# A change to a kernel

A Trainium2 kernel in raw Bass. Each change is traced through the code before it is run; then its result is given, and at the end why.

## The inputs

From the reference program:

~~~python
D_MODEL = 1024
BATCH = 1
SEQ = 256
DEPTH = 2
N_A_LAYERS = DEPTH // 2
N_B_LAYERS = DEPTH - N_A_LAYERS
A_HEADS = 8
A_DK = 128
A_DV = 128
A_KEY_W = A_HEADS * A_DK
A_VAL_W = A_HEADS * A_DV
A_CONV_CH = 2 * A_KEY_W + A_VAL_W
A_IN_W = A_CONV_CH + A_VAL_W + 2 * A_HEADS
CONV_W = 4
CHUNK = 64
B_HEADS = 8
B_DH = 128
B_W = B_HEADS * B_DH
MOBA_BLOCK = 256
MOBA_TOPK = 3
Q_SUB = 32
N_BUCKETS = 32
MAX_DIST = 2048
EPS = 1e-6
N_MIXERS = 2
RET_HEADS = 4
RET_QK_DIM = D_MODEL // RET_HEADS
RET_V_DIM = 2 * D_MODEL // RET_HEADS
RET_QK_WIDTH = RET_HEADS * RET_QK_DIM
RET_WIDTH = RET_HEADS * RET_V_DIM
ROPE_BASE = 10000.0
ATT_HEADS = 16
ATT_HEAD_DIM = 2 * D_MODEL // ATT_HEADS
ATT_WIDTH = ATT_HEADS * ATT_HEAD_DIM
LEFT_CHUNKS = 8
BAND = (LEFT_CHUNKS + 1) * CHUNK
MAX_REL = 2 * CHUNK
N_RET_LAYERS = (DEPTH + 1) // 2
N_ATT_LAYERS = DEPTH // 2
_drawn_inputs = setup_inputs
def setup_inputs(seed=0):
    out = dict(first_inputs(seed))
    for name, value in second_inputs(seed + 1).items():
        if name != "x":
            out[name + "_2"] = value
    return out
def setup_inputs(seed=0):
    import zlib
    import numpy as np
    out = dict(_drawn_inputs(seed))
    spreads = {}
    factors = {'a_norm_g': 4.999,
     'a_out_norm_g': 8.0,
     'kv_norm_g': 8.0,
     'b_norm_g': 8.0,
     'rel_bias': 2.736,
     'final_norm_g': 4.723,
     'att_q_g_2': 7.877,
     'att_k_g_2': 7.725}
    for name, (base, spread) in spreads.items():
        noise = np.random.default_rng([zlib.crc32(name.encode()), seed]).standard_normal(out[name].shape)
        drawn = base * np.exp(spread * noise) if base else spread * noise
        out[name] = jnp.asarray(drawn.astype(out[name].dtype))
    for name, factor in factors.items():
        out[name] = (out[name] * factor).astype(out[name].dtype)
    return out
~~~

## The kernel

This version passes the check below. Parts that the changes do not touch are left out, as marked.

~~~python
import numpy as np
import concourse.bass as bass
from concourse import mybir
from contextlib import ExitStack
P = 128
S = 256
D = 1024
KT = D // P
HEADS = 8
DH = 128
EPS = 1e-6
F32 = mybir.dt.float32
F32R = mybir.dt.float32r
I32 = mybir.dt.int32
# ... lines 15 to 19 left out
COLS = {}
_at = 0
for _name, _n in (("a_norm", 8), ("kv_norm", 8), ("b_norm", 8), ("final_norm", 8), ("norm2", 16), ("ret_gn", 16),
                  ("att_q", 1), ("att_k", 1), ("a_out", 1), ("conv", 96), ("cond", 8), ("ada_b", 48), ("rows", 2),
                  ("inv_freq", 1)):
    COLS[_name] = _at
    _at += _n
N_COLS = _at
C_IDENT, C_CAUSAL, C_STRICT, C_ONEHOT, N_CONST = 0, 128, 256, 384, 640
LEVELS = 7
# ... lines 30 to 36 stand in the diff
        return [job]
    if job < JOB_D:
        return [JOB_OUT_C + 2 * (job - JOB_OUT_C) + h for h in range(2)]
# ... lines 40 to 45 stand in the diff
    if JOB_B <= c < JOB_OUT_B:
        return c + (0, 1, -1, 0)[(c - JOB_B) % 4]
    return c
def two_blocks(nc, x_in, wts, ada_w, cols_in, const_in, lmask_in, w_ab, rel_b, rel_d, dtab, pos, out,
               scr_b, scr_d):
    ctx = ExitStack()
    with ctx:
        def sb(name, shape, dt=F32):
            return ctx.enter_context(nc.sbuf_tensor(name, shape, dt))
        def sem(name):
            return ctx.enter_context(nc.semaphore(name))
# ... lines 57 to 59 left out
        hhi = sb("hhi", [P, KT, S], F32R)
        hlo = sb("hlo", [P, KT, S], F32R)
# ... lines 62 to 64 left out
        ohi = sb("ohi", [P, 16, S], F32R)
        olo = sb("olo", [P, 16, S], F32R)
        x = sb("x", [P, KT, S])
        ring = sb("ada_ring", [P, 2, KT, 128])
        cols = sb("columns", [P, N_COLS])
        cst = sb("cst", [P, N_CONST])
        ones = sb("ones", [P, P])
# ... lines 72 to 74 left out
        mod = sb("mod", [P, 48])
        gsc = sb("gsc", [P, 16])
        gfin = sb("gfin", [P, 8])
        sil = sb("sil", [P, KT])
# ... lines 79 to 84 left out
        def A(at, *shape, parts=P):
            n = int(np.prod(shape))
            v = ar[0:parts, at:at + n]
            if len(shape) == 2:
                v = v.rearrange("p (a b) -> p a b", a=shape[0])
            if len(shape) == 3:
                v = v.rearrange("p (a b c) -> p a b c", a=shape[0], b=shape[1])
            return v
# ... lines 93 to 111 left out
        qsq = E(6144, 8, S)
        vn0, vn1, st = A(12288, 8, P), A(13312, 8, P), A(14336, 8, P)
# ... lines 114 to 120 stand in the diff
        ecol = sb("ecol", [P, 8])
        gq = sb("gq", [P, KT])[:, :]
        bias_at = 0
        hf, xsq = A(6144, 8, S), A(8192, 8, S)
# ... lines 125 to 130 left out
        pt = A(17152, 2, 384)
        of = A(8192, 2, S)
        sm = A(17920, 4, 4)
        cost, sint = A(3072, S), A(3328, S)
# ... lines 135 to 143 stand in the diff
        rcol = sb("rcol", [16, 1])
        fd = early[0:16, 0:512]
        ps = [ctx.enter_context(nc.psum_tensor(f"ps{i}", [P, 512], F32)) for i in range(8)]
        pj = [ps[0], ps[1]]
        ssb = ps[2]
        def slot(k):
            return ps[6 + k % 2], turn_free[k % 2], k // 2
# ... lines 151 to 157 stand in the diff
        def slot_of_values(i):
            return turn_order.index(f"values{i}")
        def slot_of_mod(i):
            return turn_order.index(f"mod{i}")
# ... lines 162 to 178 left out
        pos_in_sem = sem("pos_in")
# ... lines 180 to 194 left out
        h_ok_sem = sem("h_ok")
        dve_own_sem = sem("dve_own")
# ... lines 197 to 201 left out
        conv_ok_sem = sem("conv_ok")
# ... lines 203 to 238 left out
        o_sq_sem = sem("o_sq")
        o_split_sem = sem("o_split")
# ... lines 241 to 247 stand in the diff
        mask_ok_sem = sem("mask_ok")
        bias_ps_sem = sem("bias_ps")
        bias_sb_sem = sem("bias_sb")
        scr_out_sem = sem("scr_out")
        bias_ok_sem = sem("bias_ok")
# ... lines 253 to 257 left out
        pT_v_sem = sem("pT_v")
# ... lines 259 to 265 left out
        ce_sem = sem("ce")
        boot_sem = sem("boot")
# ... lines 268 to 274 stand in the diff
        def _(sp):
            sp.dma_start(x[:, 0:4, :], x_in[:, 0:4, :]).then_inc(x_in_sem, 16)
            sp.dma_start(x[:, 4:8, :], x_in[:, 4:8, :]).then_inc(x_in_sem, 16)
            sp.dma_start(cols[:, :], cols_in).then_inc(cols_in_sem, 16)
            for c in range(N_CHUNKS):
                if c >= RAW:
                    sp.wait_ge(lo_ok_sem, max(2 * (c - RAW) + 2, 0))
                sp.dma_start(raw[:, c % RAW, :, :].rearrange("p a b -> p (a b)"), wts[laid_at(c)]).then_inc(raw_in[c % RAW], 16)
                if c == 0:
                    sp.dma_start(cst[:, :], const_in).then_inc(const_in_sem, 16)
# ... lines 285 to 297 stand in the diff
                sp.wait_ge(bank_free[J % 2], J // 2 - 5)
                sp.dma_start(out[:, 2 * n:2 * n + 2, :], x[:, 2 * n:2 * n + 2, :]).then_inc(out_ok_sem, 16)
            sp.wait_ge(out_ok_sem, 64)
        @block.gpsimd
        def _(pool):
            pool.memset(ones[:, :], 1.0).then_inc(ones_ok_sem, 1)
# ... lines 304 to 310 left out
            for lv in range(LEVELS):
                pool.tensor_copy(lmask[:, lv, :].rearrange("p (a b) -> p a b", a=4),
                                 mask_in[:, 64 * lv:64 * lv + 64].unsqueeze(1).to_broadcast([P, 4, 64])).then_inc(mask_ok_sem, 1)
# ... lines 314 to 352 stand in the diff
            pool.tensor_scalar(ang, ang, col("inv_freq"), None, ALU.mult).then_inc(rope_in_sem, 1)
            pool.wait_ge(rope_in_sem, 2)
            pool.tensor_scalar(tr1, ang, float(1.0 / (2 * np.pi)), 12582912.0, ALU.mult, ALU.add).then_inc(rope_in_sem, 1)
            pool.wait_ge(rope_in_sem, 3)
            pool.tensor_scalar(tr1, tr1, 12582912.0, None, ALU.subtract).then_inc(rope_in_sem, 1)
# ... lines 358 to 361 left out
            for n, cc in enumerate((c1, c2, c3)):
                pool.wait_ge(rope_in_sem, 4 + 2 * n)
                pool.tensor_scalar(tr2, tr1, cc, None, ALU.mult).then_inc(rope_in_sem, 1)
                pool.wait_ge(rope_in_sem, 5 + 2 * n)
                pool.tensor_tensor(ang, ang, tr2, ALU.subtract).then_inc(rope_in_sem, 1)
            pool.wait_ge(rope_in_sem, 10)
            lim = 3.1415925
            pool.tensor_scalar(tr1, ang, lim, -lim, ALU.min, ALU.max).then_inc(fin_rope_sem, 1)
            pool.tensor_scalar(ang, ang, float(np.pi / 2), None, ALU.add).then_inc(rope_in_sem, 1)
            pool.wait_ge(rope_in_sem, 11)
            pool.tensor_scalar(tr2, ang, float(np.pi), -two_pi, ALU.is_gt, ALU.mult).then_inc(rope_in_sem, 1)
            pool.wait_ge(rope_in_sem, 12)
# ... lines 374 to 382 stand in the diff
                pool.dma_start(bias_d[a:a + 32, :, 0:256], bass.AP(scr_d.tensor, 127 - a, [[16 * 512 - 1, 32], [512, 16], [1, 256]])).then_inc(bias_ok_sem, 16)
                pool.dma_start(bias_d[a:a + 32, :, 256:384], bass.AP(scr_d.tensor, 255 - a, [[16 * 512 - 1, 32], [512, 16], [1, 128]])).then_inc(bias_ok_sem, 16)
# ... lines 385 to 392 stand in the diff
            def mm(o, l, r, start, stop, skip=True):
                return pe.matmul(o, l, r, start=start, stop=stop, skip_group_check=skip)
            def bank_empty(J):
                if J < 14:
                    pe.wait_ge(conv_ok_sem, max(J - 1, 0))
                else:
                    pe.wait_ge(bank_free[J % 2], max(J // 2 - 6, 0))
            def job(J, form, hi, lo, ready=None, split=None, at={}, heads=2):
                bank = v2(pj[J % 2])
                bank_empty(J)
                cs = chunks_of(J)
                for n, c in enumerate(cs):
                    for half in range(2):
                        unit = 2 * c + half
                        pe.wait_ge(lo_ok_sem, unit + 1)
                        for kk in range(4):
# ... lines 409 to 412 left out
                            if split is not None and kx % heads == 0:
                                pe.wait_ge(o_split_sem, split + kx // heads + 1)
                            if ready is not None and n == 0:
                                pe.wait_ge(h_ok_sem, ready + k + 1)
# ... lines 417 to 426 left out
            def sums(src, n, width, cnt_sem, cnt):
                pe.wait_ge(ss_read_sem, own_ss[0])
                for t in range(n):
                    if cnt_sem is not None:
                        pe.wait_ge(cnt_sem, cnt(t))
# ... lines 432 to 442 stand in the diff
            def key_sums(i):
# ... lines 444 to 449 left out
            for i in range(4):
                job(2 * i, "T", hhi, hlo, ready=0 if i == 0 else None)
                if i == 0:
# ... lines 453 to 457 left out
                    mm(ps[4][0:8, 0:S], A(8192, 8, parts=32), onehot, True, True).then_inc(bias_ps_sem, 1)
# ... lines 459 to 533 left out
            def taken(k):
                b, free, n = slot(k)
                pe.wait_ge(free, n)
                return b
            for lv in range(1, LEVELS):
# ... lines 539 to 552 left out
                if lv in (1, 3, 4, 5):
                    i = (1, 3, 4, 5).index(lv)
                    pe.wait_ge(silu_ok_sem, 9 + i)
                    b = taken(slot_of_values(i))
                    for hh in range(2):
                        for c in range(2):
# ... lines 559 to 568 stand in the diff
                    pe.wait_ge(xc_ok_sem, 4 * (lv - 1) + g + 1)
                    k = slot_of_level(lv, g)
                    pe.wait_ge(slot(k)[1], slot(k)[2] + 1)
# ... lines 572 to 600 left out
            for p in range(5):
                if p < 4:
# ... lines 603 to 612 left out
                    mm(taken(k)[:, :], ones[:, :], qsq[:, 2 * p:2 * p + 2, :], True, False)
                if p:
                    pe.wait_ge(qk_sq_sem, p)
# ... lines 616 to 623 stand in the diff
                q_ready()
                pe.wait_ge(t_soft_sem, 2 * (soft0 + i))
                for hh in range(2):
                    mm(ps[3 + hh][:, 0:256], qn[:, hh, P:S], kn[:, hh, :], True, False)
                    m = mm(ps[3 + hh][:, 256:384], qn[:, hh, 0:P], kn[:, hh, 0:P], False, True)
                    m.then_inc(s_ok_sem, 1)
            def attend(J0, pairs, soft0, o0, h_q, h_kv, normed, ready, extra):
                def turn(i):
                    pe.wait_ge(p_soft_sem, soft0 + i + 1)
# ... lines 633 to 640 stand in the diff
                            m = pe.transpose(turned_bank(hh, soft0)[:, a * P:a * P + P], ts[:, hh, c0:c0 + P], ident)
                        m.then_inc(pT_ok_sem, 1)
                def mix(i):
                    pe.wait_ge(pT_v_sem, 2 * (soft0 + i) + 2)
                    Jv = J0 + 4 * i + 3
                    pe.wait_ge(bank_free[Jv % 2], Jv // 2 - 5)
                    pe.wait_ge(o_split_sem, o0 + i)
# ... lines 648 to 654 left out
                for i in range(pairs):
# ... lines 656 to 673 left out
                    if normed:
                        scores(i, soft0, lambda: pe.wait_ge(qk_ok_sem, 2 * i + 2))
                    else:
# ... lines 677 to 694 stand in the diff
                    pe.wait_ge(bank_free[Jv % 2], Jv // 2 - 5)
                pe.wait_ge(sd_ok_sem, h + 1)
                pe.wait_ge(o_split_sem, 8 + h)
                for t in range(4):
# ... lines 699 to 701 left out
                    m = mm(b[:, c0 + P:c0 + S], vs[:, 1, t * P:t * P + P], sd[:, 256:384], False, t % 2 == 1)
                m.then_inc(o_ok_sem, 1)
            def sums_c(h):
                sums(lambda t: sq4[:, t, :], 4, S, o_sq_sem, lambda t: h + 1)
# ... lines 706 to 715 stand in the diff
                    sums(lambda t: xsq[:, 6 + t, :], 2, S, m1_add_sem, lambda t: 2)
                pe.wait_ge(rope_ok_sem, 2 * h + 2)
                pe.wait_ge(sd_ok_sem, h)
                for kt in range(2):
                    mm(ps[5][:, 0:256], kn[:, kt, 0:P], qn[:, kt, :], kt == 0, False)
# ... lines 721 to 741 stand in the diff
                else:
                    job(J, "T", ohi, olo)
        @block.scalar
        def _(act):
# ... lines 746 to 761 left out
            def bank(J):
# ... lines 763 to 878 left out
            for lv in range(1, LEVELS):
                J = 9 + lv
                for g in range(4):
                    b, free, n = slot(slot_of_level(lv, g))
# ... lines 883 to 904 left out
            def out_norm(p):
                p2 = slice(2 * (p % 2), 2 * (p % 2) + 2)
                b, free, n = slot(slot_of_sum(p))
# ... lines 908 to 921 left out
            def attend(J0, pairs, soft0, v0, normed):
# ... lines 923 to 1011 left out
            for h in range(5):
# ... lines 1013 to 1040 left out
                if h < 4:
                    for k in range(2):
# ... lines 1043 to 1045 left out
                        act.activation(vs[:, :, 256 * k:256 * k + 256], bank(J + 4 + k), ACT.Copy).then_inc(bank_free[(J + k) % 2], 1)
# ... lines 1047 to 1054 left out
        def _(dve):
            steps = [0]
            def own(ins):
                steps[0] += 1
                ins.then_inc(dve_own_sem, 1)
            rs_n = [0]
# ... lines 1061 to 1066 stand in the diff
                    dve.tensor_tensor(wlo[:, unit % UNITS, :, :], raw[:, c % RAW, 4 * half:4 * half + 4, :],
                                      whi[:, unit % UNITS, :, :].bitcast(F32), ALU.subtract).then_inc(lo_ok_sem, 1)
# ... lines 1069 to 1073 left out
            def bank(J):
# ... lines 1075 to 1080 left out
            def prepare(prep, gain, shift, f, rs, hi, lo, between=None, after=3):
                def lo_part(t):
                    dve.wait_ge(hh_ok_sem, 8 * prep + t + 1)
                    if shift is None:
                        dve.tensor_tensor(lo[:, t, :], f[:, t, :], hi[:, t, :].bitcast(F32), ALU.subtract).then_inc(h_ok_sem, 1)
                    else:
                        dve.scalar_tensor_tensor(out=lo[:, t, :], in0=f[:, t, :], scalar=shift(t), in1=hi[:, t, :].bitcast(F32), op0=ALU.add, op1=ALU.subtract).then_inc(h_ok_sem, 1)
                dve.wait_ge(h_ok_sem, 8 * prep)
                for t in range(KT):
                    dve.scalar_tensor_tensor(out=f[:, t, :], in0=x[:, t, :], scalar=gain(t), in1=rs, op0=ALU.mult, op1=ALU.mult).then_inc(hf_ok_sem, 1)
# ... lines 1091 to 1095 left out
            def split_o(src, tile, n):
                dve.wait_ge(dve_own_sem, steps[0])
                r = slice(tile, tile + n)
                own(dve.tensor_copy(ohi[:, r, :], src))
                dve.wait_ge(dve_own_sem, steps[0])
                return dve.tensor_tensor(olo[:, r, :], src, ohi[:, r, :].bitcast(F32), ALU.subtract)
            dve.wait_ge(cols_in_sem, 16)
            for t in range(2):
                dve.wait_ge(xsq_ok_sem, 2 * t + 2)
                dve.tensor_tensor(xsq_a[:, 4 * t:4 * t + 2, :], xsq_a[:, 4 * t:4 * t + 2, :], xsq_a[:, 4 * t + 2:4 * t + 4, :], ALU.add).then_inc(sq_ok_sem, 1)
# ... lines 1106 to 1108 left out
            def conv(J):
# ... lines 1110 to 1112 left out
                for j in (2, 1, 0):
                    c0 = 3 - j
                    for t in range(2):
                        tile = 8 * k + 2 * i + t
                        if j < 2:
                            dve.wait_ge(dve_own_sem, steps[0] - (1 if j or t == 0 else 0))
                        m = dve.scalar_tensor_tensor(out=dst[:, t, c0:S], in0=bank(J)[:, t, 0:S - c0], scalar=col("conv", 4 * tile + j), in1=dst[:, t, c0:S], op0=ALU.mult, op1=ALU.add)
# ... lines 1120 to 1134 stand in the diff
                for c in range(2):
                    for hh in range(2):
                        k = 8 * c + 2 * i + hh
                        m = dve.tensor_scalar(vr[:, 4 * i + 2 * c + hh, :], b[:, (2 * c + hh) * P:(2 * c + hh) * P + P], hc[:, 4, k:k + 1], None, ALU.mult)
                m.then_inc(free, 1)
            dve.wait_ge(ones_ok_sem, 6)
            for J in range(8):
                low(J + 1)
                conv(J)
                if J == 0:
                    dve.wait_ge(ab_ok_sem, 1)
                    own(dve.tensor_scalar(rt16[:, 0, :], ps[3][0:16, 0:S], cols[0:16, COLS["rows"]:COLS["rows"] + 1], None, ALU.add))
                    dve.wait_ge(dve_own_sem, steps[0])
                    dve.scalar_tensor_tensor(out=rt16[:, 1, :], in0=rt16[:, 0, :], scalar=-1.0, in1=rt16[:, 0, :], op0=ALU.mult, op1=ALU.max).then_inc(rows_ok_sem, 1)
                    dve.wait_ge(bias_ps_sem, 1)
                    dve.tensor_copy(fb[0:8, 0:S], ps[4][0:8, 0:S]).then_inc(bias_sb_sem, 1)
                if J == 2:
                    dve.wait_ge(rowsv_sem, 2)
                    own(dve.scalar_tensor_tensor(out=rt16[:, 2, :], in0=rt16[:, 0, :], scalar=0.0, in1=rt16[:, 1, :], op0=ALU.max, op1=ALU.add))
                    dve.wait_ge(dve_own_sem, steps[0])
                    dve.tensor_tensor(r16[:, 1, :], rt16[:, 0, :], rt16[:, 2, :], ALU.subtract)
                    own(dve.tensor_scalar(rt16[:, 1, :], rt16[:, 2, :], rcol[:, 0:1], -1.0, ALU.mult, ALU.mult))
                    dve.wait_ge(dve_own_sem, steps[0])
# ... lines 1158 to 1172 left out
            def pair_matrices(p):
# ... lines 1174 to 1181 left out
                dve.tensor_tensor(qkd[:, b4, :], v2(bq, P), ee[p % 2], ALU.mult).then_inc(nt_ok_sem, 1)
# ... lines 1183 to 1190 left out
            dve.wait_ge(mask_ok_sem, LEVELS)
# ... lines 1192 to 1203 left out
            for k in range(2):
                b, free, n = slot(k)
                dve.wait_ge(kT_ok_sem, k + 1)
# ... lines 1207 to 1224 stand in the diff
            low(16)
            for p in range(4):
# ... lines 1227 to 1236 left out
            dve.wait_ge(scr_out_sem, 32)
            for i in range(4):
                p2 = slice(2 * (i % 2), 2 * (i % 2) + 2)
                dve.wait_ge(ors_ok_sem, i + 1)
                dve.wait_ge(o_split_sem, i)
                own(dve.scalar_tensor_tensor(out=oof[:, :, :], in0=v2(ps[2 + i]), scalar=col("a_out"), in1=ors[:, p2, :], op0=ALU.mult, op1=ALU.mult))
                dve.wait_ge(dve_own_sem, steps[0])
                if i == 3:
                    dve.wait_ge(bank_free[1], 2)
                own(dve.tensor_tensor(oof[:, :, :], oof[:, :, :], zt[:, 2 * i:2 * i + 2, :], ALU.mult))
                split_o(oof[:, :, :], 2 * i, 2).then_inc(o_split_sem, 1)
            def add_x(J0, gate=None, before_last=None):
                for n in range(4):
# ... lines 1250 to 1257 stand in the diff
                    sums_done(J)
                    if gate is None:
                        dve.tensor_tensor(x[:, 2 * n:2 * n + 2, :], bank(J), x[:, 2 * n:2 * n + 2, :], ALU.add).then_inc(bank_free[J % 2], 1)
                    else:
                        for t in range(2):
# ... lines 1263 to 1269 stand in the diff
                        dve.wait_ge(s_ok_sem, 2 * si + hh + 1)
                        dve.wait_ge(pT_ok_sem, max(2 * si + hh - 1, 0))
                        own_ts = dve.scalar_tensor_tensor(out=ts[:, hh, :], in0=ps[3 + hh][:, 0:384], scalar=DH ** -0.5, in1=bias[:, 2 * i + hh, :], op0=ALU.mult, op1=ALU.add)
# ... lines 1273 to 1277 left out
                def scale_p(i):
                    for hh in range(2):
                        dve.wait_ge(e_soft_sem, 2 * (soft0 + i) + hh + 1)
                        dve.wait_ge(p_soft_sem, soft0 + i)
                        own(dve.reciprocal(sm[:, 2, 2 * hh:2 * hh + 2], sm[:, 1, 2 * hh:2 * hh + 2]))
                        dve.wait_ge(dve_own_sem, steps[0])
# ... lines 1284 to 1286 left out
                def finish(i):
                    dve.wait_ge(o_ok_sem, soft_o + i + 1)
                    dve.wait_ge(o_split_sem, soft_o + i)
                    Jz = J0 + 4 * i + (2 if normed else 1)
                    dve.wait_ge(bank_free[Jz % 2], Jz // 2 - 5)
                    own(dve.tensor_tensor(of[:, :, :], v2(ps[6]), zs[:, 2 * (i % 2):2 * (i % 2) + 2, :], ALU.mult))
                    split_o(of[:, :, :], 2 * i, 2).then_inc(o_split_sem, 1)
                soft_o = 4 if not normed else 12
                for i in range(pairs):
# ... lines 1296 to 1301 stand in the diff
                        lows(J + 1)
                    lows(J + 2)
                    if normed:
                        next_rs()
                        dve.wait_ge(s_ok_sem, 2 * (soft0 + i))
                        dve.scalar_tensor_tensor(out=qn[:, :, :], in0=qraw[:, :, :], scalar=col("att_q"), in1=rsb[:, 0:2, :], op0=ALU.mult, op1=ALU.mult).then_inc(qk_ok_sem, 1)
                    lows(J + 3)
                    if normed:
                        next_rs()
# ... lines 1311 to 1325 stand in the diff
                dve.wait_ge(hh_ok_sem, 8 * prep + t + 1)
                dve.scalar_tensor_tensor(out=lo[:, t, :], in0=hf[:, t, :], scalar=col(gain, t), in1=hi[:, t, :].bitcast(F32), op0=ALU.mult, op1=ALU.subtract).then_inc(h_ok_sem, 1)
            for n in range(4):
                dve.tensor_tensor(hf[:, 2 * n:2 * n + 2, :], x[:, 2 * n:2 * n + 2, :], wide(rsb[:, 0, :], 2), ALU.mult).then_inc(hf_ok_sem, 1)
                if n:
                    for t in (2 * n - 2, 2 * n - 1):
                        lo_of(1, t, "b_norm", ohi[:, 8:16, :], olo[:, 8:16, :])
            for t in (6, 7):
                lo_of(1, t, "b_norm", ohi[:, 8:16, :], olo[:, 8:16, :])
            for t in range(KT):
# ... lines 1336 to 1347 stand in the diff
            add_x(JOB_OUT_B, before_last=gains_of_c)
            low(JOB_C + 1)
            next_rs()
            prepare(3, lambda t: gfin[:, t:t + 1], lambda t: mod[:, t:t + 1], hf, rsb[:, 1, :], hhi, hlo)
# ... lines 1352 to 1355 left out
            def finish_c(h):
                next_rs()
                dve.wait_ge(o_split_sem, 8 + h)
                for b in range(2):
                    if b:
                        dve.wait_ge(dve_own_sem, steps[0])
                    own(dve.tensor_tensor(of[:, :, :], v2(ps[3 + b]), wide(rsb[:, 0, :], 2), ALU.mult))
                    dve.wait_ge(dve_own_sem, steps[0])
# ... lines 1364 to 1369 left out
                m.then_inc(o_split_sem, 1)
            for h in range(4):
                J = JOB_C + 6 * h
                for k, to in enumerate((qn, kn)):
# ... lines 1374 to 1383 left out
                    dve.tensor_tensor(to[:, 1, :], rt2[:, 0, :], rt1[:, 1, :], ALU.add).then_inc(rope_ok_sem, 1)
                if h == 0:
                    for n in range(2):
                        dve.wait_ge(m1_sq_sem, 4)
                        dve.wait_ge(m1_add_sem, n)
                        if n == 0:
                            dve.tensor_tensor(xsq[:, 4:8, :], xsq[:, 0:4, :], xsq[:, 4:8, :], ALU.add).then_inc(m1_add_sem, 1)
                        else:
                            dve.tensor_tensor(xsq[:, 6:8, :], xsq[:, 4:6, :], xsq[:, 6:8, :], ALU.add).then_inc(m1_add_sem, 1)
# ... lines 1393 to 1401 left out
                dve.tensor_tensor(sd, ps[5][:, 0:384], dmat[:, h, :], ALU.mult).then_inc(sd_ok_sem, 1)
# ... lines 1403 to 1406 left out
                    final_x(4 * h - 2)
                    final_x(4 * h - 1)
# ... lines 1409 to 1417 stand in the diff
            next_rs()
# ... lines 1419 to 1426 stand in the diff
    cst = np.zeros((P, N_CONST), np.float32)
    cst[:, C_IDENT:C_IDENT + P] = np.eye(P)
# ... lines 1429 to 1438 left out
    for lv in range(LEVELS):
# ... lines 1440 to 1452 left out
def laid_out(z):
# ... lines 1454 to 1485 left out
    ada = []
# ... lines 1487 to 1496 left out
    cols = np.concatenate([down(z["a_norm_g"][0]), down(z["kv_norm_g"]), down(z["b_norm_g"][0]), down(z["final_norm_g"]),
# ... lines 1498 to 1513 left out
def kernel(**inputs):
# ... lines 1515 to 1519 left out
    aps = [nc.dram_tensor(k, v.shape, mybir.dt.from_np(v.dtype), kind="ExternalInput").ap() for k, v in arrays.items()]
    out = nc.dram_tensor("out_t", (P, KT, S), F32, kind="ExternalOutput").ap()
    scr_b = nc.dram_tensor("bias_rows_b", (P, 8, 512), F32, kind="Internal").ap()
    scr_d = nc.dram_tensor("bias_rows_d", (P, 16, 512), F32, kind="Internal").ap()
    x_in, wts, ada_w, cols_in, const_in, lmask_in, w_ab, rel_b, rel_d, dtab, pos = aps
# ... lines 1525 to 1528 left out
~~~

## The check

Each version is built for the chip and then run in the instruction-level simulator with its race detector on. The run must end, and the outputs must be finite and agree with the reference within bounds. A version can fail by a data race, a semaphore race, a deadlock, NaN or inf, wrong values, a read of memory that it has not written, or a refusal by the build. The simulator fills memory that was never written with NaN and refuses most reads of bytes that still belong to an earlier tile. The race detector takes semaphore waits and drains, with what follows from them, as order. Queue order serves between TensorE's matmuls and transposes, except in the row-tile case below; on another engine it does not order a compute instruction's write after an earlier compute instruction's read, whatever the distance. It also counts as data races, when nothing orders them, two engines on one PSUM bank and 32-partition quadrant, reads included; two matmuls from different row tiles of one tiling mode into one bank and quadrant; and two Pool instructions in which different Q7 cores both read or both write the same 16 partitions, the cores being counted from each operand's start partition. A wait on an engine's compute instruction covers its earlier compute instructions. Most reads of SBUF or PSUM bytes last written under another tensor's name are refused, padding included.

## Change 1, to the kernel above

~~~diff
--- before.py
+++ after.py
@@ -30,7 +30,7 @@
 N_CHUNKS = 112
 RAW = 3
 UNITS = 4
-ADA_UNITS = 48
+ADA_PAIRS = 24
 JOB_OUT_A, JOB_B, JOB_OUT_B, JOB_C, JOB_OUT_C, JOB_D, JOB_OUT_D, N_JOBS = 16, 20, 36, 40, 64, 68, 100, 104
 def chunks_of(job):
     if job < JOB_OUT_C:
@@ -40,6 +40,7 @@
     if job < JOB_OUT_D:
         return [job + 4]
     return [JOB_OUT_D + 4 + 2 * (job - JOB_OUT_D) + h for h in range(2)]
+ADA_AT = [10, 11, 12, 13, 14, 15, 23, 26, 29, 32, 35, 43, 46, 48, 51, 53, 56, 58, 61, 63, 78, 82, 86, 90]
 def laid_at(c):
     if c < 12:
         return 3 * (c // 2) + 1 - c % 2 if c < 8 else 3 * (c - 8) + 2
@@ -114,7 +115,7 @@
         osq, ors, oof = A(15360, 4, S), A(3072, 4, S), A(8192, 2, S)
         r16 = sb("r16", [16, 2, S])
         rt16 = A(9216, 4, S, parts=16)
-        ada_sum = sb("ada_sum", [P, 12, P])
+        ada_sum = sb("ada_sum", [P, 2, P])
         lmask = sb("lmask", [P, LEVELS, 256], U8)
         mask_in = A(8704, LEVELS * 64).bitcast(I32)
         hc = sb("hc", [P, 6, 16])
@@ -135,9 +136,8 @@
         dmat = A(3584, 4, 384)
         rt1, rt2 = A(16384, 2, S), A(16896, 2, S)
         sd = A(17408, 384)
-        ang = A(5120, S)
-        posi = A(5376, S).bitcast(I32)
-        tr1, tr2 = A(5632, S), A(5888, S)
+        turns = sb("turns", [P, 4, S])
+        ang, posi, tr1, tr2 = turns[:, 0, :], turns[:, 1, :].bitcast(I32), turns[:, 2, :], turns[:, 3, :]
         sq4 = A(2048, 4, S)
         zs_c = A(6144, 8, S)
         fb = early[0:16, 512:1024]
@@ -151,7 +151,9 @@
         turn_order = ["keys0", "keys1"]
         for lv in range(1, LEVELS):
             turn_order += [f"level{lv}_{g}" for g in range(4)]
-            turn_order += {1: ["values0"], 2: ["mod0"], 3: ["values1"], 4: ["values2", "mod1"], 5: ["values3"], 6: ["mod2"]}[lv]
+            turn_order += {1: ["values0"], 3: ["values1"], 4: ["values2"], 5: ["values3"]}.get(lv, [])
+            if lv >= 2:
+                turn_order.append(f"mod{lv - 2}")
         turn_order += [f"sum{i}" for i in range(4)]
         def slot_of_level(lv, g):
             return turn_order.index(f"level{lv}_{g}")
@@ -241,7 +243,6 @@
         sil_ok_sem = sem("sil_ok")
         ada_used_sem = sem("ada_used")
         ada_mul_sem = sem("ada_mul")
-        ada_step_sem = sem("ada_step")
         mod_ok_sem = sem("mod_ok")
         sc_ok_sem = sem("sc_ok")
         m_ok_sem = sem("m_ok")
@@ -268,7 +269,7 @@
         tt_ok_sem = sem("tt_ok")
         rowsv_sem = sem("rowsv")
         raw_in = [sem(f"raw_in{i}") for i in range(RAW)]
-        ada_in = [sem(f"ada_in{i}") for i in range(2)]
+        ada_in_sem = sem("ada_in")
         bank_free = [sem(f"bank_free{i}") for i in range(2)]
         block = ctx.enter_context(nc.Block())
         @block.sync
@@ -285,13 +286,13 @@
                     sp.dma_start(A(6144, 8, 16), w_ab).then_inc(ab_in_sem, 16)
                     sp.dma_start(mask_in, lmask_in).then_inc(lmask_in_sem, 16)
                     sp.dma_start(A(8192, 8, parts=32), rel_b).then_inc(rel_in_sem, 16)
-                for u in range(ADA_UNITS):
-                    if c == ((11, 11, 12, 12, 12)[u] if u < 5 else 13 + (u - 5) // 3 if u < 26 else u - 6 if u < 42 else 76 + 2 * (u - 42)):
-                        if u >= 2:
-                            sp.wait_ge(ada_mul_sem, u - 1)
-                        sp.dma_start(ring[:, u % 2, :, :].rearrange("p a b -> p (a b)"), ada_w[u]).then_inc(ada_in[u % 2], 16)
+                for n in range(ADA_PAIRS):
+                    if c == (ADA_AT[n - 1] + 3 if n else 8):
+                        sp.wait_ge(ada_mul_sem, n)
+                        sp.dma_start(ring[:, :, :, :].rearrange("p u a b -> p u (a b)"), ada_w[2 * n:2 * n + 2].rearrange("u p f -> p u f")).then_inc(ada_in_sem, 16)
+                if c == 4:
+                    sp.dma_start(posi[:, :], pos.partition_broadcast(P)).then_inc(pos_in_sem, 16)
                 if c == JOB_B + 2:
-                    sp.dma_start(posi[:, :], pos.partition_broadcast(P)).then_inc(pos_in_sem, 16)
                     sp.dma_start(dmat[:, :, :], dtab).then_inc(dtab_in_sem, 16)
             for n in range(4):
                 J = JOB_OUT_D + n
@@ -314,39 +315,15 @@
             pool.wait_ge(const_in_sem, 16)
             pool.wait_ge(conv_ok_sem, 1)
             pool.tensor_copy(tt[:, :, :], ident.unsqueeze(1).to_broadcast([P, 16, P])).then_inc(tt_ok_sem, 1)
-            def ada_unit(u):
-                b = ring[:, u % 2, :, :]
-                pool.wait_ge(ada_in[u % 2], 16 * (u // 2 + 1))
-                pool.tensor_tensor(b, b, sil[:, :].unsqueeze(2).to_broadcast([P, KT, P]), ALU.mult).then_inc(ada_step_sem, 1)
-                pool.wait_ge(ada_step_sem, 3 * u + 1)
-                pool.tensor_tensor(b[:, 0:4, :], b[:, 0:4, :], b[:, 4:8, :], ALU.add).then_inc(ada_step_sem, 1)
-                pool.wait_ge(ada_step_sem, 3 * u + 2)
-                pool.tensor_tensor(b[:, 0:2, :], b[:, 0:2, :], b[:, 2:4, :], ALU.add).then_inc(ada_step_sem, 1)
-                pool.wait_ge(ada_step_sem, 3 * u + 3)
-                if u >= 12:
-                    pool.wait_ge(ada_used_sem, u - 11)
-                pool.tensor_tensor(ada_sum[:, u % 12, :], b[:, 0, :], b[:, 1, :], ALU.add).then_inc(ada_mul_sem, 1)
             pool.dma_start(fd[:, 127:384], rel_d).then_inc(rel_d_in_sem, 16)
             pool.wait_ge(rel_d_in_sem, 16)
             pool.tensor_scalar(fd[:, 0:127], fd[:, 127:254], 0.0, fd[:, 127:128], ALU.mult, ALU.add).then_inc(fd_ok_sem, 1)
             pool.tensor_scalar(fd[:, 384:512], fd[:, 255:383], 0.0, fd[:, 383:384], ALU.mult, ALU.add).then_inc(fd_ok_sem, 1)
-            pool.wait_ge(sil_ok_sem, 1)
-            pool.wait_ge(conv_ok_sem, 8)
-            for u in range(6):
-                ada_unit(u)
             pool.wait_ge(fd_ok_sem, 2)
             pool.wait_ge(nt_ok_sem, 4)
             pool.dma_start(scr_d[0:32].rearrange("p h t -> h p t"), fd[:, :].unsqueeze(1).to_broadcast([16, 32, 512])).then_inc(scr_out_sem, 16)
             pool.wait_ge(bias_sb_sem, 1)
             pool.dma_start(scr_b[0:32].rearrange("p h t -> h p t"), fb[0:8, :].unsqueeze(1).to_broadcast([8, 32, 512])).then_inc(scr_out_sem, 16)
-            for u in range(6, 30):
-                ada_unit(u)
-            pool.wait_ge(scr_out_sem, 32)
-            pool.wait_ge(o_split_sem, 4)
-            bias_b = A(bias_at, 8, 384)
-            for a in range(0, P, 32):
-                pool.dma_start(bias_b[a:a + 32, :, 0:256], bass.AP(scr_b.tensor, 127 - a, [[8 * 512 - 1, 32], [512, 8], [1, 256]])).then_inc(bias_ok_sem, 16)
-                pool.dma_start(bias_b[a:a + 32, :, 256:384], bass.AP(scr_b.tensor, 255 - a, [[8 * 512 - 1, 32], [512, 8], [1, 128]])).then_inc(bias_ok_sem, 16)
             pool.wait_ge(pos_in_sem, 16)
             pool.tensor_copy(ang, posi).then_inc(rope_in_sem, 1)
             pool.wait_ge(rope_in_sem, 1)
@@ -374,9 +351,12 @@
             pool.tensor_tensor(tr2, tr2, ang, ALU.add).then_inc(rope_in_sem, 1)
             pool.wait_ge(rope_in_sem, 13)
             pool.tensor_scalar(tr2, tr2, lim, -lim, ALU.min, ALU.max).then_inc(fin_rope_sem, 1)
-            pool.wait_ge(h_ok_sem, 24)
-            for u in range(30, 42):
-                ada_unit(u)
+            pool.wait_ge(scr_out_sem, 32)
+            pool.wait_ge(o_split_sem, 4)
+            bias_b = A(bias_at, 8, 384)
+            for a in range(0, P, 32):
+                pool.dma_start(bias_b[a:a + 32, :, 0:256], bass.AP(scr_b.tensor, 127 - a, [[8 * 512 - 1, 32], [512, 8], [1, 256]])).then_inc(bias_ok_sem, 16)
+                pool.dma_start(bias_b[a:a + 32, :, 256:384], bass.AP(scr_b.tensor, 255 - a, [[8 * 512 - 1, 32], [512, 8], [1, 128]])).then_inc(bias_ok_sem, 16)
             pool.wait_ge(o_split_sem, 12)
             bias_d = A(bias_at, 16, 384)
             for a in range(0, P, 32):
@@ -385,8 +365,6 @@
             pool.wait_ge(bias_ok_sem, 2 * 128)
             pool.memset(bias_d[0:64, :, 192:256], NEG).then_inc(boot_sem, 1)
             pool.memset(bias_d[0:64, :, 320:384], NEG).then_inc(boot_sem, 1)
-            for u in range(42, ADA_UNITS):
-                ada_unit(u)
         @block.tensor
         def _(pe):
             own_ss = [0]
@@ -432,11 +410,18 @@
                     m = mm(ssb[:, 0:width], ones[:, :], src(t), t == 0, t == n - 1)
                 m.then_inc(ss_ok_sem, 1)
                 own_ss[0] += 1
-            def ada(u, bank=ps[7]):
-                if u % 6 == 0 and u >= 24:
-                    pe.wait_ge(mod_ok_sem, u // 6 - 3)
-                pe.wait_ge(ada_mul_sem, u + 1)
-                mm(bank[:, u % 6:u % 6 + 1], ada_sum[:, u % 12, :], ones[:, 0:1], True, True).then_inc(ada_used_sem, 1)
+            def ada(n, bank=ps[7]):
+                pe.wait_ge(ada_mul_sem, n + 1)
+                for u in range(2):
+                    m = mm(bank[:, u:u + 1], ada_sum[:, u, :], ones[:, 0:1], True, True)
+                m.then_inc(ada_used_sem, 1)
+            def ada_after(J, late=2):
+                for n in range(6, ADA_PAIRS):
+                    if ADA_AT[n] - 1 + (4 if J >= JOB_D else 2) == (J + 4 if J >= JOB_D else J):
+                        if J >= JOB_D:
+                            pe.wait_ge(pT_v_sem, 2 * (4 + (J - JOB_D) // 4))
+                        pe.wait_ge(mod_ok_sem, n - 5)
+                        ada(n)
             pe.wait_ge(ones_ok_sem, 6)
             sums(lambda t: xsq_a[:, 4 * (t // 2) + t % 2, :], 4, S, sq_ok_sem, lambda t: t // 2 + 1)
             pe.wait_ge(const_in_sem, 16)
@@ -559,10 +544,8 @@
                             n = 2 * c + hh
                             m = pe.transpose(b[:, n * P:n * P + P], vsil[i % 2][:, hh, c * P:c * P + P], ident)
                     m.then_inc(vT_ok_sem, 1)
-                if lv in (2, 4, 6):
-                    b = taken(slot_of_mod(lv // 2 - 1))
-                    for u in range(3 * lv - 6, 3 * lv):
-                        ada(u, b)
+                if lv >= 2:
+                    ada(lv - 2, taken(slot_of_mod(lv - 2)))
                 parts(J, 0, 4)
                 for g in range(4):
                     b = ps[2 + g]
@@ -616,8 +599,8 @@
                     mm(slot(slot_of_sum(p - 1))[0][:, :], ones[:, :], osq[:, 2 * ((p - 1) % 2):2 * ((p - 1) % 2) + 2, :], False, True).then_inc(os_ok_sem, 1)
             for J in range(JOB_OUT_A, JOB_B):
                 job(J, "T", ohi, olo, split=0 if J == JOB_OUT_A else None)
-                for u in {JOB_OUT_A + 1: range(18, 24), JOB_OUT_A + 3: range(24, 30)}.get(J, ()):
-                    ada(u)
+                if J == JOB_OUT_A + 1:
+                    ada(5)
             def x_sums(n):
                 sums(lambda t: xsq[:, t, :], 8, S, sq_ok_sem, lambda t: 4 * n - 2 + t // 2 + 1)
             def scores(i, soft0, q_ready):
@@ -633,8 +616,8 @@
                     if soft0 == 0:
                         pe.wait_ge(ss_read_sem, own_ss[0])
                     for hh in range(2):
-                        if soft0 == 4 and i == 5:
-                            pe.wait_ge(mod_ok_sem, 5)
+                        if soft0 == 4 and hh and 1 <= i < 5:
+                            pe.wait_ge(mod_ok_sem, 15 + i)
                         if soft0 + i:
                             pe.wait_ge(pT_v_sem, 2 * (soft0 + i) - 1 + hh)
                         for a, c0 in enumerate((256, 0, 128)):
@@ -677,18 +660,13 @@
                         scores(i, soft0, lambda: banks_copied(J))
                 return lambda: turn(pairs - 1), lambda: mix(pairs - 1)
             x_sums(1)
-            def ada_b(J):
-                for u in {35: (36, 37, 38)}.get(J, (J + 2,) if 28 <= J < 34 else ()):
-                    ada(u)
-            turn_last, mix_last = attend(JOB_B, 4, 0, 4, (ohi[:, 8:16, :], olo[:, 8:16, :]), (hhi, hlo), False, (8, 16), ada_b)
+            turn_last, mix_last = attend(JOB_B, 4, 0, 4, (ohi[:, 8:16, :], olo[:, 8:16, :]), (hhi, hlo), False, (8, 16), ada_after)
             for J in range(JOB_OUT_B, JOB_C):
                 if J == JOB_OUT_B:
                     job(J, "T", ohi, olo, split=4, at={4: turn_last, 6: mix_last})
                 else:
                     job(J, "T", ohi, olo)
-                if J == JOB_OUT_B + 1:
-                    for u in range(39, 42):
-                        ada(u)
+                ada_after(J)
             x_sums(2)
             def mix_c(h):
                 for Jv in (JOB_C + 6 * h + 4, JOB_C + 6 * h + 5):
@@ -706,10 +684,13 @@
             for h in range(4):
                 J = JOB_C + 6 * h
                 job(J, "T", hhi, hlo, ready=24 if h == 0 else None)
+                ada_after(J)
                 if h:
                     mix_c(h - 1)
                 job(J + 1, "T", hhi, hlo)
+                ada_after(J + 1)
                 job(J + 2, "T", hhi, hlo)
+                ada_after(J + 2)
                 if h:
                     sums_c(h - 1)
                 else:
@@ -721,21 +702,20 @@
                     m = mm(ps[5][:, 256:384], kn[:, kt, P:S], qn[:, kt, P:S], False, kt == 1)
                 m.then_inc(sc_ok_sem, 1)
                 job(J + 3, "T", hhi, hlo)
+                ada_after(J + 3)
                 job(J + 4, "S", hhi, hlo)
+                ada_after(J + 4)
                 job(J + 5, "S", hhi, hlo)
+                ada_after(J + 5)
             mix_c(3)
             for J in range(JOB_OUT_C, JOB_D):
                 if J == JOB_OUT_C:
                     job(J, "T", ohi, olo, split=8, at={8: lambda: sums_c(3)}, heads=4)
                 else:
                     job(J, "T", ohi, olo)
+                ada_after(J)
             x_sums(3)
-            def ada_d(J):
-                if J == 91:
-                    pe.wait_ge(pT_v_sem, 18)
-                    for u in range(42, ADA_UNITS):
-                        ada(u)
-            turn_last, mix_last = attend(JOB_D, 8, 4, 12, (hhi, hlo), (hhi, hlo), True, (32, 32), ada_d)
+            turn_last, mix_last = attend(JOB_D, 8, 4, 12, (hhi, hlo), (hhi, hlo), True, (32, 32), ada_after)
             for J in range(JOB_OUT_D, N_JOBS):
                 if J == JOB_OUT_D:
                     job(J, "T", ohi, olo, split=12, at={8: turn_last, 12: mix_last})
@@ -1061,6 +1041,13 @@
             def low(c, halves=range(2)):
                 if c >= N_CHUNKS:
                     return
+                low_only(c, halves)
+                if c in ADA_AT[6:]:
+                    n = ADA_AT.index(c)
+                    if 6 < n <= 20:
+                        take_mod(n - 1)
+                    pair_sums(n)
+            def low_only(c, halves=range(2)):
                 for half in halves:
                     unit = 2 * c + half
                     dve.wait_ge(hi_ok_sem, unit + 1)
@@ -1120,15 +1107,26 @@
                         if j:
                             own(m)
                 m.then_inc(conv_ok_sem, 1)
-            def mod_of_slot(i):
-                b, free, n = slot(slot_of_mod(i))
-                dve.wait_ge(ada_used_sem, 6 * i + 6)
-                a0 = COLS["ada_b"] + 6 * i
-                dve.tensor_tensor(mod[:, 6 * i:6 * i + 6], b[:, 0:6], cols[:, a0:a0 + 6], ALU.add).then_inc(free, 1)
-            def take_mod(i):
-                dve.wait_ge(ada_used_sem, 6 * i + 6)
-                a0 = COLS["ada_b"] + 6 * i
-                dve.tensor_tensor(mod[:, 6 * i:6 * i + 6], ps[7][:, 0:6], cols[:, a0:a0 + 6], ALU.add).then_inc(mod_ok_sem, 1)
+            def pair_sums(n):
+                dve.wait_ge(ada_in_sem, 16 * (n + 1))
+                for k in range(KT):
+                    b = ring[:, :, k, :]
+                    if k < 2:
+                        own(dve.tensor_scalar(b, b, sil[:, k:k + 1], None, ALU.mult))
+                    else:
+                        dve.wait_ge(dve_own_sem, steps[0] - 1)
+                        own(dve.scalar_tensor_tensor(out=b, in0=b, scalar=sil[:, k:k + 1], in1=ring[:, :, k - 2, :], op0=ALU.mult, op1=ALU.add))
+                dve.wait_ge(dve_own_sem, steps[0])
+                if n:
+                    dve.wait_ge(ada_used_sem, n)
+                dve.tensor_tensor(ada_sum[:, :, :], ring[:, :, 6, :], ring[:, :, 7, :], ALU.add).then_inc(ada_mul_sem, 1)
+            def take_mod(n, bank=ps[7], taken=mod_ok_sem):
+                dve.wait_ge(ada_used_sem, n + 1)
+                a0 = COLS["ada_b"] + 2 * n
+                dve.tensor_tensor(mod[:, 2 * n:2 * n + 2], bank[:, 0:2], cols[:, a0:a0 + 2], ALU.add).then_inc(taken, 1)
+            def mod_of_slot(n):
+                b, free, _ = slot(slot_of_mod(n))
+                take_mod(n, b, free)
             def take_values(i):
                 b, free, n = slot(slot_of_values(i))
                 dve.wait_ge(vT_ok_sem, i + 1)
@@ -1207,18 +1205,21 @@
                 for n in range(4):
                     m = dve.tensor_scalar(kdec[:, 4 * k + n, :], b[:, n * P:n * P + P], ecol[:, 4 * k + n:4 * k + n + 1], None, ALU.mult)
                 m.then_inc(free, 1)
+            dve.wait_ge(sil_ok_sem, 1)
+            pair_sums(0)
             dve.wait_ge(ce_sem, 2)
             for lv in range(1, LEVELS - 1):
                 if lv in (1, 3, 4, 5):
                     take_values((1, 3, 4, 5).index(lv))
-                if lv in (2, 4):
-                    mod_of_slot(lv // 2 - 1)
+                if lv >= 2:
+                    mod_of_slot(lv - 2)
                 for g in range(4):
                     take_rows(lv, g)
                 if lv <= 3:
                     conv(8 + lv)
                 low(10 + lv)
-            mod_of_slot(2)
+                pair_sums(lv)
+            mod_of_slot(LEVELS - 3)
             for g in range(4):
                 dve.wait_ge(tp_ok_sem, 4 * (LEVELS - 1) + g + 1)
                 dve.tensor_copy(uu[0:64, 4 * g:4 * g + 4, 64:P], ps[2 + g][0:64, 256:512].rearrange("p (a b) -> p a b", b=64)).then_inc(u_ok_sem, 1)
@@ -1250,8 +1251,6 @@
                     J = J0 + n
                     if n == 3 and before_last is not None:
                         before_last()
-                    if J in (JOB_OUT_A + 2, JOB_OUT_B + 2):
-                        take_mod(3 if J < JOB_B else 6)
                     for c in chunks_of(J):
                         if n or c > chunks_of(J0)[0] or J0 == JOB_OUT_A:
                             low(c + 1)
@@ -1263,7 +1262,7 @@
                             k = 2 * n + t
                             m = dve.scalar_tensor_tensor(out=x[:, k, :], in0=bank(J)[:, t, :], scalar=mod[:, gate + k:gate + k + 1], in1=x[:, k, :], op0=ALU.mult, op1=ALU.add)
                         m.then_inc(bank_free[J % 2], 1)
-            def attend(J0, pairs, soft0, bias, normed, modded):
+            def attend(J0, pairs, soft0, bias, normed):
                 def scores_in(i):
                     si = soft0 + i
                     for hh in range(2):
@@ -1296,6 +1295,8 @@
                     J = J0 + 4 * i
                     if i:
                         lows(J)
+                        if normed and 2 <= i < 6:
+                            take_mod(18 + i)
                         scores_in(i - 1)
                         scale_p(i - 1)
                     if normed or i:
@@ -1311,15 +1312,11 @@
                         dve.scalar_tensor_tensor(out=kn[:, :, :], in0=kraw[:, :, :], scalar=col("att_k"), in1=rsb[:, 2:4, :], op0=ALU.mult, op1=ALU.mult).then_inc(qk_ok_sem, 1)
                     if i:
                         finish(i - 1)
-                    if i in modded:
-                        take_mod(modded[i])
-                    if not normed and i in (0, 3):
-                        take_mod(4 if i == 0 else 5)
                 scores_in(pairs - 1)
                 scale_p(pairs - 1)
                 low(chunks_of(J0 + 4 * pairs)[0] + 1)
                 finish(pairs - 1)
-            add_x(JOB_OUT_A)
+            add_x(JOB_OUT_A, before_last=lambda: take_mod(5))
             low(JOB_B + 1)
             next_rs()
             def lo_of(prep, t, gain, hi, lo):
@@ -1336,12 +1333,13 @@
                 lo_of(2, t, "kv_norm", hhi, hlo)
             low(JOB_B + 2)
             dve.wait_ge(bias_ok_sem, 128)
-            attend(JOB_B, 4, 0, A(bias_at, 8, 384), False, {})
+            attend(JOB_B, 4, 0, A(bias_at, 8, 384), False)
             def scaled_gain(l):
                 own(dve.scalar_tensor_tensor(out=gsc[:, 8 * l:8 * l + 8], in0=mod[:, 24 * l + 8:24 * l + 16], scalar=1.0, in1=cols[:, COLS["norm2"] + 8 * l:COLS["norm2"] + 8 * l + 8], op0=ALU.add, op1=ALU.mult))
             def gains_of_c():
-                for i in range(3):
-                    dve.wait_ge(slot(slot_of_mod(i))[1], slot(slot_of_mod(i))[2] + 1)
+                for n in range(LEVELS - 2):
+                    dve.wait_ge(slot(slot_of_mod(n))[1], slot(slot_of_mod(n))[2] + 1)
+                dve.wait_ge(mod_ok_sem, 3)
                 scaled_gain(0)
                 dve.wait_ge(dve_own_sem, steps[0])
                 own(dve.tensor_tensor(gfin[:, :], gsc[:, 0:8], cols[:, COLS["final_norm"]:COLS["final_norm"] + 8], ALU.mult))
@@ -1409,9 +1407,9 @@
                 lows(J + 5)
             low(JOB_OUT_C + 1)
             finish_c(3)
-            dve.wait_ge(mod_ok_sem, 1)
-            add_x(JOB_OUT_C, gate=16)
-            dve.wait_ge(mod_ok_sem, 4)
+            dve.wait_ge(mod_ok_sem, 7)
+            add_x(JOB_OUT_C, gate=16, before_last=lambda: take_mod(19))
+            dve.wait_ge(mod_ok_sem, 15)
             scaled_gain(1)
             dve.wait_ge(dve_own_sem, steps[0])
             low(chunks_of(JOB_D)[0] + 1)
@@ -1419,8 +1417,8 @@
             prepare(4, lambda t: gsc[:, 8 + t:9 + t], lambda t: mod[:, 24 + t:25 + t], hf, rsb[:, 0, :], hhi, hlo)
             dve.wait_ge(bias_ok_sem, 256)
             dve.wait_ge(boot_sem, 2)
-            attend(JOB_D, 8, 4, A(bias_at, 16, 384), True, {5: 7})
-            dve.wait_ge(mod_ok_sem, 5)
+            attend(JOB_D, 8, 4, A(bias_at, 16, 384), True)
+            dve.wait_ge(mod_ok_sem, 19)
             add_x(JOB_OUT_D, gate=40)
 def shape_tables():
     import math
~~~

### Trace

1. The hunks in order.
- `ADA_AT` has 24 entries: indices 0-5 are 10..15, then 23 (6), 26 (7), 29, 32, 35 (10), 43, 46, 48, 51, 53, 56, 58, 61, 63 (19), 78 (20), 82, 86, 90 (23).
- `ada_sum` shrinks to `[P, 2, P]`. `ang`, `posi`, `tr1`, `tr2` move from the arena into a new buffer `turns`.
- `turn_order` gets `mod0..mod4`, at levels 2 to 6. `ada_step` goes, and `ada_in` becomes one semaphore.
- SP loads pairs into the whole ring, and the position DMA moves to c = 4.
- Pool loses its ada units; the rope runs before the bias_b loads, and the `h_ok` wait goes.
- PE gets `ada(n)`, `ada_after` and new `mod_ok` waits in `turn`.
- DVE gets `pair_sums`, `take_mod` calls in `low`, `add_x` and `attend`, and new `mod_ok` counts.

2. SP loads. Pair 0 loads at c = 8 with a wait of 0. Pair n loads at c = `ADA_AT[n-1]+3` after `ada_mul_sem` reaches n. Pair 1: c = 13 needs chunk 10 split and `pair_sums(0)`. Pair 13: c = 49 needs chunk 46 split and `pair_sums(12)`, which follows `low(46)`; `pair_sums(13)` follows `low(48)`. Pair 23: c = 89 needs `pair_sums(22)`, after `low(86)`. A DVE wait never sits before the split that SP needs. The single `ada_in_sem` is clean, since DMA n+1 issues only after DVE passed `16*(n+1)`.

3. `pair_sums` arithmetic. Do the two chains 0-2-4-6 and 1-3-5-7 read unfinished values? At k the wait is `steps[0] - 1`, which covers step k-2; the last add waits for all steps. Operands are [P,2,128] float32 in SBUF with a [P,1] scalar, which VectorE takes. The Trainium skill's page on VectorE says its drain does not make a same-engine read-after-write safe, and these semaphore waits supply the order.

4. Level loop. `pair_sums(1)` at DVE level 1 waits `ada_used_sem` 1, from `ada(0)` at PE level 2. The turns are L2 = 7..10 and mod0 = 11, so `taken(11)` needs five odd releases (1, 3, 5, 7, 9), none of them a later DVE step on the printed lines; mod0 was already awaited by DVE at the next step of the old code. Level 4: values2 = 22, mod2 = 23, needing 16 and 17, both freed by DVE at level 3. Level 6: mod4 = 34 needs values3 = 28, freed at level 5. This closes, as far as the printed lines go; the level bodies themselves are left out.

5. Rope buffers. `turns` is private; SP writes `posi` and Pool waits `pos_in_sem` 16, so no arena bytes are shared any more. The ACT lines that read `fin_rope_sem` and write `cost` are left out. Pool's remaining bias_b loads keep `scr_out_sem` 32 and `o_split_sem` 4; bias_d keeps 12.

6. Middle pairs. `take_mod(5)` in `add_x(JOB_OUT_A)` gives `mod_ok_sem` 1, and `take_mod(n)` gives n-4. `ada_after(J)` below JOB_D runs pair n at J = `ADA_AT[n]+1`. Pair 12: c = 46, J = 47; `take_mod(12)` runs in `low(48)`, after split 47, so PE can reach it. Gains: mod 8:16 needs pairs 4 to 7, and the wait 3 is take 7. Gate 16:24 needs pair 11, count 7. mod 32:40 needs pair 19, count 15. All agree.

7. Pair 19 is taken how often? `add_x(JOB_OUT_C, ..., before_last=lambda: take_mod(19))` takes it once. Then `low(78)` finds n = 20, `6 < n <= 20` holds, and `take_mod(19)` runs again, in attend D at i = 1. That adds an extra `mod_ok` increment (16) and reads `ps[7][:, 0:2]` during the attention. The wait in `turn` for `hh` suggests that ps[7] is a turned bank there, but `turned_bank` and the place of `turn(0)` are left out, so a race at this read is possible and not proved. mod[38:40] has already been used by then.

8. Pairs 20 to 23 on PE. For J >= JOB_D the test is `ADA_AT[n] - 1 + 4 == J + 4`, so pair 20 runs only at J = 77; 81, 85 and 89 follow. Before it, `pe.wait_ge(pT_v_sem, 2 * (4 + (J - JOB_D) // 4))` gives (77-68)//4 = 2, so the wait is 12.

9. What does 12 mean? `mix(i)` waits `2 * (soft0 + i) + 2` for its pair to be copied. With soft0 = 4, pair 0 of D ends at 10 and pair 1 at 12. So `ada(20)` needs `turn(1)` of D to have been issued and copied. `turn(1)` needs `p_soft_sem` at soft0 + 2 = 6, which follows the softmax of pair 1.

10. DVE at i = 2: `lows(J)` with J = 76, then `if normed and 2 <= i < 6: take_mod(18 + i)`, which is `take_mod(20)`, and only then `scores_in(1)` and `scale_p(1)`. `take_mod(20)` begins with `dve.wait_ge(ada_used_sem, 21)`. Each `ada` increments once, so the 21st increment is `ada(20)` itself.

11. Could another path break this? The `ts` values of pair 1 are first written by `scores_in(1)`, which stands behind `take_mod(20)` in the DVE queue; without them `scale_p(1)`, `p_soft` 6, `turn(1)` and `pT_v` 11 and 12 cannot come. PE holds at J = 77 on `pT_v` 12 (or at `turn(1)` on `p_soft`, if that is issued first). The extra `mod_ok` of step 7 does not touch `ada_used`. So DVE waits for PE and PE waits for DVE. The replaced code waited 18 at J = 91 and took its value after `scores_in(4)` and `scale_p(4)`, which left no cycle.

12. Weighing. The cycle `take_mod(20)` → `ada(20)` → `pT_v` 12 → `turn(1)` → `scores_in(1)` holds on every schedule from printed lines. The doubled take of pair 19 comes slightly earlier and may also be a PSUM race, but it rests on left-out lines. The forecast is a hang in the last attention, at its third pair.

Verdict before the run: it deadlocks (chance of passing: 5 in 100).

### Result

The version failed with a data race.

~~~text
PsumBankConflict: PSUM bank conflict (core 0): DVE READ(ps7) and the earlier PE WRITE(ps7) both use PSUM bank 7, partitions 0-31, and nothing orders them: the earlier instruction is PE instruction #4410 and engine DVE is only synchronized with PE instructions through #4357.
Prior Instruction I-5452 :  PE Matmult out=[dt.float32@ps7_set+128:[[512, 128], [1, 128]]] in=[dt.float32@cst_set:[[640, 128], [1, 128]], dt.float32@arena_set+16768:[[18432, 128], [1, 128]]] start_tensor_calc=True stop_tensor_calc=True is_transpose=True tile_size=(128, 128) tile_position=(0, 0) 
Current Instruction I-10713 : DVE TensorTensor wait:S[ada_used]>=20 out=[dt.float32@mod_set+38:[[48, 128], [1, 2]]] in=[dt.float32@ps7_set:[[512, 128], [1, 2]], dt.float32@columns_set+209:[[222, 128], [1, 2]]] op=AluOpType.add  update:S[mod_ok]++1
~~~

## Trying a fix

Step 7 found this: the DVE read with `ada_used` >= 20 into `mod_set+38` is the second `take_mod(19)`, from `low(78)`, against PE #4410, pair 0's transpose into ps7. End the range before 20. The cycle of steps 8-11 remains, so pairs 20-23 run two jobs earlier.

~~~diff
--- before.py
+++ after.py
@@ -418,5 +418,5 @@
             def ada_after(J, late=2):
                 for n in range(6, ADA_PAIRS):
-                    if ADA_AT[n] - 1 + (4 if J >= JOB_D else 2) == (J + 4 if J >= JOB_D else J):
+                    if ADA_AT[n] + 1 == (J + 4 if J >= JOB_D else J):
                         if J >= JOB_D:
                             pe.wait_ge(pT_v_sem, 2 * (4 + (J - JOB_D) // 4))
@@ -1045,5 +1045,5 @@
                 if c in ADA_AT[6:]:
                     n = ADA_AT.index(c)
-                    if 6 < n <= 20:
+                    if 6 < n < 20:
                         take_mod(n - 1)
                     pair_sums(n)
~~~

Pair 19 is taken once, for count 15. Pairs 20-23 run at J = 75, 79, 83, 87 behind `pT_v_sem` 10, 12, 14, 16, so `ada(20)` follows pair 0's copies and precedes `take_mod(20)`; `turn(1)` then waits for 16. The old J = 91 had the same place in its group. The left-out place of `turn` inside the jobs and any later hidden fault remain the risk. Chance of passing: 85 in 100.

The patched version passed the check.

The run confirms that no race, hang or wrong value remains under the check; the patched version was not run on a chip. The range edit cures the race. No run tested the `ADA_AT[n] + 1` hunk alone, so its need rests on steps 8 to 11. The patch keeps the whole change and gives up two jobs of room before each of `ada(20)` to `ada(23)`. Calling #4410 pair 0's transpose rests on left-out lines.

## Why change 1 failed

The rule is the checker's: two engines on one PSUM bank and 32-partition quadrant need an order, even at disjoint columns. Before the change ps7 was guarded on both sides in the last attention: PE waited `pT_v` 18 before its units at J = 91, and `turn` of pair 5 waited `mod_ok_sem` 5 for DVE's take.

The second fault's rule is that a wait must not need a step queued behind the wait it releases; J = 75 needs only pair 0's copies.

A chip is exposed too: by the Trainium skill's page on PSUM, a TensorE write and a VectorE read overlapping in one bank and quadrant raise `PSUM_COLLISION`, status 1004, and the read may be wrong. Columns 38 and 39 were already consumed by `scaled_gain(1)`, so the status is this read's main harm; the hang at i = 2 would still follow.

The trace in hindsight. Step 7 found the double take, its place and the bank, then called the race "possible and not proved". Step 12 put it "slightly earlier" yet ranked the hang first. Step 7 did not look for an order: printed DVE lines between `scale_p(0)` and `lows(J + 1)` show no wait on the transposes, and the detector judges order, not timing. `pe.wait_ge(mod_ok_sem, 15 + i)` under `hh` in `turn`, and the `pT_v` wait before `ada(n)`, both show ps7 shared with the transposes.

The hang of steps 8 to 11 recounts correctly. It lies at i = 2, after the race, and no run showed it; the patched version removes it together with the race.

Step 4 miscounted predecessors: slots 22 and 23 follow 20 and 21, and slot 34 follows 32, not 28.

To carry over. When a change takes results out of a PSUM bank from several call sites, list every index each site takes; for each take, and above all for an index taken twice, check what else is given that bank and which waits order it against the read. Rank an unordered pair met earlier in the queue ahead of a later hang.
